# A change to a kernel

A Trainium2 kernel in raw Bass. Each change is traced through the code before it is run; then its result is given, and at the end why.

## The inputs

From the reference program:

~~~python
D_MODEL = 1024
BATCH = 1
SEQ = 512
DEPTH = 1
D_SSM = 512
SSM_GROUP = 16
N_SSM_GROUPS = D_SSM // SSM_GROUP
SSM_STATE = 64
D_ATTN = 512
HEAD_DIM = 64
N_HEADS = D_ATTN // HEAD_DIM
D_MIX = D_SSM + D_ATTN
D_IN = D_SSM + 3 * D_ATTN
MOBA_BLOCK = 256
MOBA_TOPK = 3
Q_CHUNK = 32
N_BUCKETS = 32
MAX_DISTANCE = 128
N_MEM = 256
X_HEADS = 4
X_HEAD_DIM = 128
D_X = X_HEADS * X_HEAD_DIM
D_FF = 2816
CONV_W = 3
EPS = 1e-6
NEG = -1e30
kernel_name = 'hybrid_s5_moba_memxattn_convffn'
~~~

The reference program's inputs, by name, type and shape:

~~~text
x: float32 [1, 512, 1024]
mem: float32 [1, 256, 1024]
norm_mix: float32 [1, 1024]
w_in: float32 [1, 1024, 2048]
attn_qn: float32 [1, 64]
attn_kn: float32 [1, 64]
ssm_lam_re: float32 [1, 32, 64]
ssm_lam_im: float32 [1, 32, 64]
ssm_log_step: float32 [1, 32]
ssm_b_re: float32 [1, 32, 64, 16]
ssm_b_im: float32 [1, 32, 64, 16]
ssm_c_re: float32 [1, 32, 16, 64]
ssm_c_im: float32 [1, 32, 16, 64]
ssm_d: float32 [1, 512]
ssm_w_glu: float32 [1, 512, 512]
ssm_b_glu: float32 [1, 512]
gnorm_ssm: float32 [1, 512]
gnorm_attn: float32 [1, 512]
w_out: float32 [1, 1024, 1024]
rel_bias: float32 [32, 8]
norm_xattn: float32 [1, 1024]
norm_mem: float32 [1, 1024]
x_wq: float32 [1, 1024, 512]
x_wkv: float32 [1, 1024, 1024]
x_wo: float32 [1, 512, 1024]
x_qn: float32 [1, 128]
x_kn: float32 [1, 128]
norm_ffn: float32 [1, 1024]
ffn_w_up: float32 [1, 1024, 5632]
ffn_conv_w: float32 [1, 3, 1, 5632]
ffn_conv_b: float32 [1, 5632]
ffn_w_down: float32 [1, 2816, 1024]
~~~

## The kernel

This version passes the check below. Parts that the changes do not touch are left out, as marked.

~~~python
import math
from contextlib import ExitStack
import numpy as np
import concourse.bass as bass
from concourse import mybir
T = 512
TT = T // 128
D = 1024
KD = D // 128
DS = 512
G, CG, NS = 32, 16, 64
GP = G // 2
# ... lines 13 to 21 left out
L = 8
NC = T // L
QG = 8
NQ = G // QG
# ... lines 26 to 36 left out
U_SSM, U_Q, U_K, U_V, U_MK, U_MV = 0, 4, 8, 12, 16, 20
# ... lines 38 to 66 left out
def layer(nc, A, out):
    f32, f32r = mybir.dt.float32, mybir.dt.float32r
    ALU, ACT, AX = mybir.AluOpType, mybir.ActivationFunctionType, mybir.AxisListType
    scr_u = nc.dram_tensor("scr_u", (DS, L, NC), f32).ap()
# ... lines 71 to 73 left out
    with ctx:
        def sb(name, shape, dt=f32):
            return ctx.enter_context(nc.sbuf_tensor(name, shape, dt))
        def sem(name):
            return ctx.enter_context(nc.semaphore(name))
# ... lines 79 to 90 left out
        pw = sb("pw", [128, 2, GP, L + 1])
# ... lines 92 to 99 left out
        ps = sb("ps", [128, GP, L + 1])
# ... lines 101 to 110 left out
        w1 = region(2048, 2, 2, 512)
        bias = region(0, H, 512)
        R0 = 4096
        ca = region(R0, 2, 2, QP * (L + 1) * CG)
        kt = region(R0 + 3328, QG, 128)
        toep = region(R0 + 4352, QG, 128)
        ub = region(R0 + 5376, G, NC)
        zb = region(R0 + 7424, 2, QP, NC)
        dtmp = region(R0 + 7936, 4, QP, NC)
        ptmp = region(R0 + 8960, 2, 576)
        yb = region(R0 + 10112, 512)
        bmat = region(R0 + 10112, 2, GP, CG)
        yst = region(R0 + 10624, 512)
        cmat = region(R0 + 11136, 3, GP, CG)
        bb = region(R0 + 11904, 2, GP, CG)
        ptb = region(R0, 4, 512)
        yrow = region(R0 + 2048, TT, 512)
        mkrow = region(R0 + 4096, MT, 512)
        kxT = region(R0 + 5120, XH, M)
        yasq = region(R0 + 6144, 4, 128)
        yasum = region(R0 + 6656, TT, 128)
        hres = region(R0 + 7808, TT, D)
        hff_flat = region(0, FT * T)
        R1 = R0 + 12416
        uT = region(R1, NQ, T)
        xv = region(R1, MT, 512)
        yT = region(R0 + 5376, NQ, T)
        xt = region(0, KD, T)
        qk = region(R1 + 2048, TT, 512)
        sg = region(R1 + 2048, 4, 512)
        pt_far = region(R1 + 1024, 4, 256)
        gffn = region(0, D)
        xbc = qk[:, 2, :]
        x3row = region(R1 + 4096, 2, D)
        vrow = region(R1 + 4096, TT, 512)
        mrow = region(R1 + 4096, 2048)
        R2 = R1 + 6144
        w1p = [region(at, 2, 512) for at in (R0 + 2304, R2 + 2048, R2 + 3072, R0 + 2304)]
        turn_at = [region(at, GP, NC) for at in (R0 + 1152, R2)]
        qT = region(R2, 4, T)
        kT = region(R2 + 2048, 4, T)
        head_sq = {"q": pbuf, "k": kT}
        xr = region(R2, TT, D)
        cv = region(R2, 4, T)
        memT = mrow.rearrange("p (k t) -> p k t", k=KD)
        memr = region(R2 + 2048, MT, D)
# ... lines 157 to 162 stand in the diff
        par_in, gain_in = sem("par_in"), sem("gain_in")
        c_in, b_in = sem("c_in"), sem("b_in")
        bias_in, far_ok = sem("bias_in"), sem("far_ok")
        su0_out, su_out, u0_in, u_in = sem("su0_out"), sem("su_out"), sem("u0_in"), sem("u_in")
        t_in = [sem(f"t_in{q}") for q in range(NQ)]
        sy_out = [sem(f"sy_out{q}") for q in range(NQ)]
        y_in = [sem(f"y_in{q}") for q in range(NQ)]
        h_in, gffn_in = sem("h_in"), sem("gffn_in")
        out_done = sem("out_done")
        ident_ok, zero_ok, ones_ok = sem("ident_ok"), sem("zero_ok"), sem("ones_ok")
        half_ok, sums_ok = sem("half_ok"), sem("sums_ok")
        gq_ready = sem("gq_ready")
        dve_step, act_step, pool_step = sem("dve_step"), sem("act_step"), sem("pool_step")
        hi_done, lo_done = sem("hi_done"), sem("lo_done")
        unit_used = sem("unit_used")
        bank_full = [sem(f"bank_full{i}") for i in range(8)]
        bank_free = [sem(f"bank_free{i}") for i in range(8)]
        act_hi = sem("act_hi")
        sum_ready, t_ready, down_used = sem("sum_ready"), sem("t_ready"), sem("down_used")
        down_in = [sem(f"down_in{i}") for i in range(3)]
        stage_in, stage_out = sem("stage_in"), sem("stage_out")
        left_ready = sem("left_ready")
        h_hi, h_lo, dw_hi, dw_lo = sem("h_hi"), sem("h_lo"), sem("dw_hi"), sem("dw_lo")
        sq_done = sem("sq_done")
        ms_ready = sem("ms_ready")
        rs_ready, pow_ready = sem("rs_ready"), sem("pow_ready")
        xn_ready = sem("xn_ready")
        xr_ready, x2r_ready = sem("xr_ready"), sem("x2r_ready")
        lre_ready = sem("lre_ready")
        stp_ready, sa_ready, mag_ready = sem("stp_ready"), sem("sa_ready"), sem("mag_ready")
        ang_ready, sin_ready = sem("ang_ready"), sem("sin_ready")
        den_ready, turn_ready, ph_ready = sem("den_ready"), sem("turn_ready"), sem("ph_ready")
        w1p_ready, ca_ready = sem("w1p_ready"), sem("ca_ready")
        ab_ready, pw_ready = sem("ab_ready"), sem("pw_ready")
        mem_ready, zz_ready = sem("mem_ready"), sem("zz_ready")
        gelu_ready, glu_in, hb_ready = sem("gelu_ready"), sem("glu_in"), sem("hb_ready")
        y2_ready, ysq_ready, ysum_ready = sem("y2_ready"), sem("ysq_ready"), sem("ysum_ready")
        ym_ready = sem("ym_ready")
        logit_ready, pv_done = sem("logit_ready"), sem("pv_done")
        rl_ready, rlrow_ready, ya_ready = sem("rl_ready"), sem("rlrow_ready"), sem("ya_ready")
        yasq_ready, yasum_ready = sem("yasq_ready"), sem("yasum_ready")
        qr_ready = sem("qr_ready")
        conv_ready, gate_ready = sem("conv_ready"), sem("gate_ready")
        hff_ready, res_ready = sem("hff_ready"), sem("res_ready")
        cube_sq, cube_ready, cube_tanh, half_ready = (sem(n) for n in ("cube_sq", "cube_ready", "cube_tanh", "half_ready"))
        QXT_BANK, XO_BANK, W_BANK = (0, 1, 2, 0), (1, 0, 1, 7), (2, 1, 2, 0, 2, 1, 3, 2)
# ... lines 209 to 212 left out
        def plan():
            use(4, "xb")
# ... lines 215 to 265 left out
        DONE = {U_SSM + 3: "u3"}
        DONE.update({U_Q + 3: "q3", U_K + 3: "k3", U_V + 3: "v3", U_MK + 3: "mk1", U_MV + 3: "mv1",
# ... lines 268 to 283 left out
        def read(eng, name, r=0):
            bank, n = uses[name]
            eng.wait_ge(bank_full[bank], r + (n + 1))
            return pb[bank]
        def drained(ins, name):
            ins.then_inc(bank_free[uses[name][0]], 1)
        def after_drain(eng, name, r=0):
            bank, n = uses[name]
            eng.wait_ge(bank_free[bank], r + (n + 1))
# ... lines 293 to 299 left out
        def pt_evac(eng, copy, s):
# ... lines 301 to 309 left out
            if s != SS_AT:
                drained(ins, f"pt{s}")
            return p
        def xp_evac(eng, copy, s):
# ... lines 314 to 319 left out
            drained(copy(ptb[:, s % 2, 0:M], read(eng, f"xp{s}")[:, 0:M]), f"xp{s}")
        def to_tokens(a):
            return a.rearrange("p (k i) -> p i k", i=L)
# ... lines 323 to 330 left out
        def chunk_src(c, r=0):
            u = 2 * c
            if u < U_MK:
                p, j = (u - U_Q) // 4, (u - U_Q) // 2 % 2
# ... lines 335 to 380 left out
        def split_hi(act, u, r=0):
# ... lines 382 to 385 left out
            if g is None:
                ins = nc.scalar.activation(w_unit(u, 0), raw_unit(u), ACT.Copy)
            else:
                for k in range(2):
                    ins = nc.scalar.activation(w_unit(u, 0)[:, k, :], raw_unit(u)[:, k, :], ACT.Copy,
                                               scale=gcol[:, g + k:g + k + 1])
            ins.then_inc(hi_done, 1)
        def split_lo(dve, u, r=0):
            dve.wait_ge(hi_done, r * 4 + (u + 1))
            g = unit_gain(u)
            if g is None:
                ins = nc.vector.tensor_tensor(w_unit(u, 1), raw_unit(u), w_unit(u, 0).bitcast(f32), ALU.subtract)
            else:
                for k in range(2):
                    ins = nc.vector.scalar_tensor_tensor(
# ... lines 401 to 456 left out
            EVC[n] = at
            at += k
        sq = sb("sq", [128, at])
        ms = sb("ms", [128, at])
        rs = sb("rs", [128, at])
        rt = sb("rt", [128, 2, 32])
        def ev(t, name):
            return t[:, EVC[name]:EVC[name] + EV[EVN[name]][1]]
        junk = qk[:, 0:2, :].rearrange("p a b -> p (a b)")
        junk_late = region(R1 + 1024, 1024)
        sqr_x = region(R0 + 6144, 2, 512)
        mhalf = sb("mhalf", [128, 32])
        hbglu = sb("hbglu", [128, 4])
        n_sq = [0]
        def row_square(act, event, t, row):
            if n_sq[0] > 0:
                act.wait_ge(sq_done, n_sq[0])
            n_sq[0] += 1
            c = EVC[event] + t
            to = {"x": junk, "me": junk}.get(event[0:2], junk_late)
            nc.scalar.activation(to[:, 0:row.shape[1]], row, ACT.Square, accum_out=sq[:, c:c + 1])\
                .then_inc(sq_done, 1)
        block = ctx.enter_context(nc.Block())
        @block.sync
        def _(sync):
            def piece_load(i):
                k, n = PIECES[i]
                sync.dma_start(xt[:, k:k + n, :],
                               A["xt"][k * 128:(k + n) * 128, :].rearrange("(k p) t -> p k t", p=128))\
                    .then_inc(piece_in[i] if i else x0_in, 16)
                sync.dma_start(piece_raw(k, n).rearrange("p (k n) -> p k n", k=n), w_in[:, k:k + n, 0:DS])\
                    .then_inc(piece_in[i], 16)
            def x_load(t):
                sync.dma_start(xr[:, t, :], A["x"][0, t * 128:(t + 1) * 128, :]).then_inc(x_in[t], 16)
            sync.dma_start(first[:, :], A["first"]).then_inc(par_in, 16)
            for i in range(len(PIECES)):
                piece_load(i)
            sync.dma_start(bmat.rearrange("p i a c -> p (i a c)"), A["ssm_b"]).then_inc(b_in, 16)
            for t in range(TT):
                x_load(t)
            load_chunk(sync, 2)
            sync.dma_start(cmat[:, 0:2].rearrange("p i a c -> p (i a c)"), A["ssm_c"]).then_inc(c_in, 16)
            load_chunk(sync, 3)
            sync.dma_start(cols[:, :], A["cols"]).then_inc(gain_in, 16)
            sync.wait_ge(sq_done, TT)
# ... lines 502 to 508 stand in the diff
                v = scr_u.rearrange("(g c) i k -> i c g k", c=CG)
                for d in range(L):
                    sync.dma_start(ub[d * CG:(d + 1) * CG, groups, :], v[L - 1 - d][:, groups, :]).then_inc(done, 16)
            def t_load(q):
                after_drain(sync, f"ka{q}")
                after_drain(sync, f"kb{q}")
                if q == 0:
                    sync.wait_ge(zero_ok, 1)
                else:
                    read(sync, f"yo{q - 1}")
                for d in range(L):
                    sync.dma_start(toep[d * CG:(d + 1) * CG, :, (L - 1 - d) * CG:],
                                   kt[0:CG, :, 0:(d + 1) * CG]).then_inc(t_in[q], 16)
            def y_write(q):
                after_drain(sync, f"yo{q}")
                sync.dma_start(scr_y[q].rearrange("p g k -> p (g k)"), yb).then_inc(sy_out[q], 16)
            def y_back(q):
                sync.wait_ge(sy_out[q], 16)
                if q >= 1:
                    sync.wait_ge(zz_ready, q)
                v = scr_y[q].rearrange("(j c) g k -> g c j k", c=CG)
                for g in range(QG):
                    sync.dma_start(yst[g * CG:(g + 1) * CG, :].rearrange("p (j k) -> p j k", j=L), v[g])\
                        .then_inc(y_in[q], 16)
            u_write(0)
            sync.wait_ge(su0_out, 16)
            u_read(slice(0, QG), u0_in)
            for q in range(1, NQ):
                u_write(q)
            sync.dma_start(memT, A["memt"].rearrange("(k p) t -> p k t", p=128)).then_inc(memt_in, 16)
            sync.wait_ge(su_out, 16 * (NQ - 1))
            u_read(slice(QG, G), u_in)
            t_load(0)
            def bias_load():
                after_drain(sync, f"vi{NQ - 1}")
                sync.dma_start(bias[:, :, 256:512], A["bias"].rearrange("p (h n) -> p h n", h=H)).then_inc(bias_in, 16)
            for q in range(NQ - 1):
                if q == 2:
                    load_chunk(sync, 10)
                y_write(q)
                t_load(q + 1)
                if q == 2:
                    bias_load()
                y_back(q)
            load_chunk(sync, 11)
# ... lines 554 to 610 left out
        def _(pool):
# ... lines 612 to 697 left out
            def w1p_table(q):
                o = [view(w1p[q][:, i, :], QP, L, CG) for i in range(2)]
                table(q, L, bb[:, 0], bc[:, 0], bc[:, 1], o, ALU.add).then_inc(w1p_ready, 1)
                pool.wait_ge(w1p_ready, q + 1)
            def ca_table(q):
                if q >= 2:
                    after_drain(pool, f"yo{q - 2}")
                o = [view(ca[:, q % 2, i, :], QP, L + 1, CG) for i in range(2)]
                table(q, L + 1, cmat[:, 0], bc[:, 2], cmat[:, 2], o, ALU.subtract).then_inc(ca_ready, 1)
# ... lines 707 to 741 left out
            nc.gpsimd.tensor_scalar_mul(sg[:, 2, :], uT[:, 3, :], 0.5).then_inc(half_ready, 1)
# ... lines 743 to 789 left out
        def _(act):
            n_step = [0]
            def link(ins):
                n_step[0] += 1
                ins.then_inc(act_step, 1)
                act.wait_ge(act_step, n_step[0])
            def A_(o, i, f, **k):
                return nc.scalar.activation(o, i, f, **k)
            def inv_root(name):
                act.wait_ge(ms_ready, EVN[name] + 1)
                w = EV[EVN[name]][1]
                link(A_(rt[:, 0, 0:w], ev(ms, name), ACT.Ln))
                A_(ev(rs, name), rt[:, 0, 0:w], ACT.Exp, scale=-0.5).then_inc(rs_ready, 1)
            def piece_hi(i):
                k, n = PIECES[i]
                def w_hi():
                    act.wait_ge(piece_in[i], 32 if i else 16)
                    A_(piece_w(0, k, n), piece_raw(k, n), ACT.Copy).then_inc(k_hi if k + n - 1 in (0, 2) else hi_done, 1)
                if i > 0:
                    w_hi()
                else:
                    act.wait_ge(x0_in, 16)
                for d in range(k, k + n):
                    ins = A_(xs[:, 0, d, :], xt[:, d, :], ACT.Copy, scale=nmix[:, d:d + 1])
                ins.then_inc(u_hi, 1)
                if i == 0:
                    w_hi()
            def x_square(t):
                act.wait_ge(x_in[t], 16)
                row_square(act, "x", t, xr[:, t, :])
            act.wait_ge(par_in, 16)
            A_(sp[:, 2, :], lam[:, 2 * GP:3 * GP], ACT.Exp).then_inc(stp_ready, 1)
            act.wait_ge(sa_ready, 1)
            A_(sp[:, 5, :], sp[:, 3, :], ACT.Exp)
            A_(sp[:, 6, :], sp[:, 3, :], ACT.Exp, scale=float(L)).then_inc(mag_ready, 1)
            for i in range(4):
                piece_hi(i)
            act.wait_ge(ang_ready, 1)
            A_(sp[:, 8, :], sp[:, 7, :], ACT.Sin)
            A_(sp[:, 10, :], sp[:, 7, :], ACT.Sin, scale=0.5).then_inc(sin_ready, 1)
            piece_hi(4)
            piece_hi(5)
            for t in range(TT):
                x_square(t)
            split_hi(act, U_Q)
# ... lines 835 to 840 stand in the diff
            for t in range(MT):
                row_square(act, "mem", t, memr[:, t, :])
            act.wait_ge(gain_in, 16)
            c = COL["attn_qn"]
            A_(gq[:, :], gcol[:, c:c + 1], ACT.Copy, scale=HD ** -0.5).then_inc(gq_ready, 1)
            def evac(name, dst, src=lambda p: p[:, :]):
                drained(A_(dst, src(read(act, name)), ACT.Copy), name)
            def weights_in(q):
                if q >= 2:
                    read(act, f"vi{q - 2}")
                evac(f"w1r{q}", w1[:, q % 2, 0, :])
                evac(f"w1i{q}", w1[:, q % 2, 1, :])
            def kernels_in(q):
                if q >= 1:
                    act.wait_ge(t_in[q - 1], 16 * L)
                for b, n in enumerate("ab"):
                    p = read(act, f"k{n}{q}")
                    for a in range(QP):
                        last = A_(kt[0:CG, 2 * a + b, :], p[32 * a:32 * a + CG, 0:128], ACT.Copy)
                    drained(last, f"k{n}{q}")
            def y_out(q):
                if q >= 1:
                    act.wait_ge(sy_out[q - 1], 16)
                for b, n in enumerate("eo"):
                    drained(A_(yb.rearrange("p (a b k) -> p a b k", b=2, k=NC)[:, :, b, :],
                               read(act, f"y{n}{q}")[:, 0:QP * NC].rearrange("p (a k) -> p a k", a=QP), ACT.Copy),
                            f"y{n}{q}")
            def rows(name, dst, tiles=range(TT)):
                for t in tiles:
                    c = EVC["x"] + t
                    p = read(act, f"{name}{t}")
                    ins = A_(dst[:, t, :], p[:, :], ACT.Copy, scale=rs[:, c:c + 1])
                    if name in head_sq:
                        ins = A_(head_sq[name][:, t, :], p[:, :], ACT.Square, scale=rs[:, c:c + 1])
                    drained(ins, f"{name}{t}")
            def m_hi(i):
                if i == 0:
                    act.wait_ge(memt_in, 16)
                for k in (2 * i, 2 * i + 1):
                    c = COL["norm_mem"] + k
                    A_(bs[:, 0, k * M:(k + 1) * M], memT[:, k, :], ACT.Copy, scale=gcol[:, c:c + 1]).then_inc(act_hi, 1)
            def qt_evac(t):
                p = read(act, f"qt{t}")[:, :].rearrange("p (a b) -> p a b", a=4)
                drained(A_(qT[:, :, t * 128:(t + 1) * 128], p, ACT.Copy, scale=gq[:, 0:1]), f"qt{t}")
            def kt_evac(t):
                c = COL["attn_kn"]
                drained(A_(kT[:, :, t * 128:(t + 1) * 128], read(act, f"kt{t}")[:, :].rearrange("p (a b) -> p a b", a=4),
                           ACT.Copy, scale=gcol[:, c:c + 1]), f"kt{t}")
            def gelu(q):
                act.wait_ge(zz_ready, q + 1)
                A_(to_tokens(yT[:, q, :]), uT[:, q, :].rearrange("p (i k) -> p i k", i=L), ACT.Gelu_apprx_tanh)\
                    .then_inc(gelu_ready, 1)
            split_hi(act, 7)
            load_chunk(act, 4)
            weights_in(0)
            split_hi(act, 8)
            act.wait_ge(turn_ready, 1)
            A_(ph[:, 1], turn_at[1], ACT.Sin, scale=-2 * math.pi)
            A_(ph[:, 0], turn_at[0], ACT.Sin, scale=-2 * math.pi, bias=quart[:, 0:1]).then_inc(ph_ready, 1)
# ... lines 900 to 906 stand in the diff
            split_hi(act, 11)
            load_chunk(act, 6)
            y_out(0)
            weights_in(1)
            kernels_in(1)
            split_hi(act, 12)
            load_chunk(act, 7)
            act.wait_ge(gq_ready, 1)
            qt_evac(0)
            split_hi(act, 13)
            for t in range(1, TT):
                qt_evac(t)
            y_out(1)
            rows("k", qk, (0, 1))
            split_hi(act, 14)
            weights_in(2)
            rows("k", qk, (2, 3))
            kernels_in(2)
            split_hi(act, 15)
            load_chunk(act, 8)
            split_hi(act, 16)
            for i in range(4):
                m_hi(i)
            split_hi(act, 17)
            load_chunk(act, 9)
            y_out(2)
            weights_in(3)
            split_hi(act, 18)
            rows("v", vrow, (0,))
            kernels_in(3)
            for t in range(1, TT):
                rows("v", vrow, (t,))
                kt_evac(t - 1)
            split_hi(act, 19)
            kt_evac(TT - 1)
            split_hi(act, 20)
            for q in range(3):
                gelu(q)
            split_hi(act, 21)
            y_out(3)
            def mem_rows(name, dst, t):
                c = EVC["mem"] + t
                drained(A_(dst[:, t, :], read(act, f"{name}{t}")[:, :], ACT.Copy, scale=rs[:, c:c + 1]), f"{name}{t}")
            def tile_hi(name, dst):
                A_(dst, read(act, name)[:, :].rearrange("p (a n) -> p a n", a=4), ACT.Copy).then_inc(act_hi, 1)
            def ya_square(t):
# ... lines 953 to 957 left out
            def ya_hi(t):
                after_drain(act, f"pv{t}")
                A_(xs[:, 0, 4:8, t * 128:(t + 1) * 128], yrow[:, t, :].rearrange("p (a n) -> p a n", a=4), ACT.Copy)\
                    .then_inc(act_hi, 1)
            def factors_in(t):
                drained(A_(yrow[:, t, :], read(act, f"rl{t}")[:, :], ACT.Copy), f"rl{t}")
            def kx_in(i):
                drained(A_(kxT[:, 2 * i:2 * i + 2, :].rearrange("p h m -> p (h m)"), read(act, f"kx{i}")[:, :],
                           ACT.Copy, scale=gcol[:, COL["x_kn"]:COL["x_kn"] + 1]), f"kx{i}")
            def probabilities(s):
# ... lines 968 to 972 left out
                drained(A_(pbuf[:, s % 4, 0:n], p[:, 0:n], ACT.Exp, scale=-1.0, bias=nmx[:, s:s + 1],
# ... lines 974 to 979 left out
            for s in range(TT * H):
                if s % 2 == 1:
                    pt_evac(act, lambda o, i: A_(o, i, ACT.Copy), s - 1)
# ... lines 983 to 987 left out
                if s in GLU_AT:
# ... lines 989 to 991 left out
                    drained(A_(sg[:, m, :], read(act, f"z{m}")[:, :], ACT.Tanh, scale=0.5, bias=hbglu[:, m:m + 1]), f"z{m}")
                if s - 2 in GLU_AT:
# ... lines 994 to 996 left out
                    A_(xs[:, 0, c, :], yT[:, c, :], ACT.Copy, scale=gcol[:, g:g + 1]).then_inc(act_hi, 1)
# ... lines 998 to 1000 left out
                if s == 4:
                    act.wait_ge(zz_ready, NQ)
                    A_(sg[:, 3, :], uT[:, 3, :], ACT.Square).then_inc(cube_sq, 1)
# ... lines 1004 to 1037 left out
            def qx_rows(t):
                c = EVC["x2"] + t
                p = read(act, f"qx{t}")
                A_(qk[:, t, :], p[:, :], ACT.Copy, scale=rs[:, c:c + 1])
                if t >= 2:
                    act.wait_ge(ms_ready, EVN[f"qx{t - 2}"] + 1)
                drained(A_(sqr_x[:, t % 2, :], p[:, :], ACT.Square, scale=rs[:, c:c + 1]), f"qx{t}")
# ... lines 1045 to 1048 left out
            def x_probabilities(s):
# ... lines 1050 to 1056 left out
                link(A_(nmx[:, 48 + s:49 + s], nmx[:, 32 + s:33 + s], ACT.Copy, scale=rs[:, c:c + 1]))
                drained(A_(pbuf[:, s % 2, 0:M], p[:, 0:M], ACT.Exp, scale=rs[:, c:c + 1], bias=nmx[:, 48 + s:49 + s],
                           accum_out=lsum[:, 32 + s:33 + s]), f"xs{s}")
            x_probabilities(0)
            for s in range(TT * XH):
                if s % 2 == 1:
                    xp_evac(act, lambda o, i: A_(o, i, ACT.Copy), s - 1)
# ... lines 1064 to 1099 left out
            def down_hi(g):
                act.wait_ge(down_in[g % 3], landed(g))
                for n, (x, w, src) in enumerate(w_pieces(g)):
                    if g >= 2:
                        slot_used(act, g - 2, x + w - 1)
                    A_(w_block(g, 0)[:, x * 512:(x + w) * 512], src, ACT.Copy).then_inc(dw_hi, 1)
            def hidden_hi(g):
# ... lines 1107 to 1112 left out
                for x, w, src in h_pieces(g):
                    ins = A_(h_block(g, 0)[:, x * 256:(x + w) * 256], src, ACT.Copy)
# ... lines 1115 to 1125 left out
        def _(dve):
# ... lines 1127 to 1132 left out
            def tt(o, a, b, op):
                return V.tensor_tensor(o, a, b, op)
# ... lines 1135 to 1210 left out
            def turn_step():
                link(V.tensor_scalar_mul(c(19), c(7), L / (2 * math.pi)))
# ... lines 1213 to 1219 left out
            ta, tb, tc = turn_at[0], turn_at[1], ph[:, 0]
            def turns(step):
                if step == 0:
                    tt(ta, c(21).unsqueeze(2).to_broadcast(shape), steps, ALU.mult)
                    link(tt(tb, c(22).unsqueeze(2).to_broadcast(shape), steps, ALU.mult))
                if step == 1:
                    link(tt(tc, ta, tb, ALU.add))
                    link(V.tensor_scalar_add(tc, tc, MAGIC))
                if step == 2:
                    link(stt(tc, tc, MAGIC, ta, ALU.subtract, ALU.subtract))
                    link(tt(tb, tb, tc, ALU.subtract))
                if step == 3:
                    link(ts(tb, tb, 0.4999999, -0.4999999, ALU.min, ALU.max))
                    stt(ta, tb, -1.0, tb, ALU.mult, ALU.max).then_inc(turn_ready, 1)
            dve.wait_ge(par_in, 16)
            V.tensor_scalar_min(c(11), lam[:, 0:GP], -1e-4).then_inc(lre_ready, 1)
            for i in range(4):
                piece_lo(i)
            dve.wait_ge(lre_ready, 1)
            tt(c(12), c(11), c(11), ALU.mult)
            link(tt(c(23), lam[:, GP:2 * GP], lam[:, GP:2 * GP], ALU.mult))
            link(tt(c(12), c(12), c(23), ALU.add))
            V.reciprocal(c(12), c(12)).then_inc(den_ready, 1)
            dve.wait_ge(ang_ready, 1)
            turn_step()
            piece_lo(4)
            piece_lo(5)
            dve.wait_ge(ab_ready, 1)
            for m in (1, 2, 4):
                t = [turn_at[0][:, :, i * 4:i * 4 + m] for i in range(4)]
                b = [pw[:, i, :, m:m + 1].to_broadcast([128, GP, m]) for i in range(2)]
                a = [pw[:, i, :, 1:1 + m] for i in range(2)]
                tt(t[0], a[0], b[0], ALU.mult)
                tt(t[1], a[1], b[1], ALU.mult)
                tt(t[2], a[0], b[1], ALU.mult)
                link(tt(t[3], a[1], b[0], ALU.mult))
                tt(pw[:, 0, :, m + 1:2 * m + 1], t[0], t[1], ALU.subtract)
                last = tt(pw[:, 1, :, m + 1:2 * m + 1], t[2], t[3], ALU.add)
                if m < 4:
                    link(last)
                else:
                    last.then_inc(pw_ready, 1)
            dve.wait_ge(sq_done, TT)
            mean_sq("x")
            dve.wait_ge(pw_ready, 1)
# ... lines 1265 to 1280 stand in the diff
            split_lo(dve, U_Q + 3)
            turns(3)
            dve.wait_ge(sq_done, TT + MT)
            mean_sq("mem")
            split_lo(dve, 8)
            def m_lo(i):
                if i == 0:
                    dve.wait_ge(memt_in, 16)
                for k in (2 * i, 2 * i + 1):
                    cc, at = COL["norm_mem"] + k, slice(k * M, (k + 1) * M)
                    lo_of(memT[:, k, :], bs[:, 0, at], bs[:, 1, at], gcol[:, cc:cc + 1])
            def scan(q):
                if q == 0:
                    dve.wait_ge(ph_ready, 1)
                else:
                    after_drain(dve, f"vi{q - 1}")
                    read(dve, f"yo{q - 1}")
                co, si = (ph[:, i, q * QP:(q + 1) * QP, :] for i in range(2))
                n = QP * NC
                def quad(bank, half):
                    return bank[:, half * n:(half + 1) * n].rearrange("p (g k) -> p g k", g=QP)
                br, bi = read(dve, f"vr{q}"), read(dve, f"vi{q}")
                r0, r1, i0, i1 = quad(br, 0), quad(br, 1), quad(bi, 0), quad(bi, 1)
                tt(r1, r0, co, ALU.mult)
                tt(dtmp[:, 0], i0, si, ALU.mult)
                tt(dtmp[:, 1], r0, si, ALU.mult)
                link(tt(i0, i0, co, ALU.mult))
                tt(r1, r1, dtmp[:, 0], ALU.add)
                link(tt(i0, i0, dtmp[:, 1], ALU.subtract))
                for g in range(QP):
                    decay = sp[:, 6, q * QP + g:q * QP + g + 1].to_broadcast([128, NC])
                    V.tensor_tensor_scan(i1[:, g, :], decay, r1[:, g, :], 0.0, ALU.mult, ALU.add)
                    last = V.tensor_tensor_scan(r0[:, g, :], decay, i0[:, g, :], 0.0, ALU.mult, ALU.add)
                link(last)
                tt(r1, i1, co, ALU.mult)
                tt(dtmp[:, 2], r0, si, ALU.mult)
                tt(dtmp[:, 3], r0, co, ALU.mult)
                link(tt(i1, i1, si, ALU.mult))
                drained(tt(zb[:, 0], r1, dtmp[:, 2], ALU.subtract), f"vr{q}")
                drained(tt(zb[:, 1], i1, dtmp[:, 3], ALU.add), f"vi{q}")
            def skip_in(q):
                dve.wait_ge(y_in[q], 16 * QG)
                g = gcol[:, COL["ssm_d"] + q:COL["ssm_d"] + q + 1]
                stt(uT[:, q, :], uT[:, q, :], g, yst, ALU.mult, ALU.add).then_inc(zz_ready, 1)
            def transposed(pre, dst, gain, scale, tiles=range(TT)):
                for t in tiles:
                    p = read(dve, f"{pre}{t}")
                    drained(ts(dst[:, :, t * 128:(t + 1) * 128], p[:, :].rearrange("p (a b) -> p a b", a=4),
                               gcol[:, COL[gain]:COL[gain] + 1], scale, ALU.mult, ALU.mult), f"{pre}{t}")
            scan(0)
            split_lo(dve, 9)
# ... lines 1332 to 1339 stand in the diff
            V.tensor_scalar_mul(hbglu[:, :], gcol[:, b:b + 4], 0.5).then_inc(hb_ready, 1)
            root("mem", mem_ready)
            split_lo(dve, 13)
            skip_in(0)
            head_event("k", qk, (0, 1), H, "k", False)
            split_lo(dve, 14)
            head_event("k", qk, (2, 3), H, "k")
            scan(2)
            for i in range(4):
                m_lo(i)
            split_lo(dve, 15)
            split_lo(dve, 16)
            head_rows("k", qk, range(TT), H, HD)
            skip_in(1)
            split_lo(dve, 17)
            split_lo(dve, 18)
            scan(3)
            split_lo(dve, 19)
            skip_in(2)
            split_lo(dve, 20)
            dve.wait_ge(bias_in, 16)
            dve.wait_ge(far_ok, 1)
            def normalise(bank, l0, heads, width, t):
                p = read(dve, bank)
                link(V.reciprocal(rl[:, 0:heads], lsum[:, l0:l0 + heads]))
                drained(tt(yrow[:, t, :].rearrange("p (h n) -> p h n", h=heads),
                           p[:, :].rearrange("p (h n) -> p h n", h=heads),
                           rl[:, 0:heads].unsqueeze(2).to_broadcast([128, heads, width]), ALU.mult), bank)
                after_drain(dve, bank)
            def tile_lo(name, hi, lo, last=True):
                ins = lo_of(read(dve, name)[:, :].rearrange("p (a n) -> p a n", a=4), hi, lo)
                drained(ins, name)
            def ya_scale(t):
                p = read(dve, f"pv{t}")
                after_drain(dve, f"rl{t}")
                drained(tt(yrow[:, t, :], p[:, :], yrow[:, t, :], ALU.mult), f"pv{t}")
            def ya_lo(t):
                at = slice(t * 128, (t + 1) * 128)
                lo_of(yrow[:, t, :].rearrange("p (a n) -> p a n", a=4), xs[:, 0, 4:8, at], xs[:, 1, 4:8, at])\
                    .then_inc(ya_ready, 1)
            def inverse_sums(t):
                after_drain(dve, f"sc{H * t + H - 1}")
                V.reciprocal(rl[:, H * t:H * t + H], lsum[:, H * t:H * t + H]).then_inc(rl_ready, 1)
            def residual(name, t, half, factor=1.0):
                o = hres[:, t, half * 512:(half + 1) * 512]
                drained(stt(o, read(dve, name)[:, :], factor, o, ALU.mult, ALU.add), name)
# ... lines 1386 to 1396 left out
            for s in range(TT * H):
# ... lines 1398 to 1404 left out
                if s == SS_AT:
                    drained(V.tensor_copy(ev(sq, "ss"), p[:, 384:384 + TT]), f"pt{SS_AT}")
# ... lines 1407 to 1414 left out
                if s == 5:
                    dve.wait_ge(cube_sq, 1)
                    stt(sg[:, 3, :], sg[:, 3, :], 1.0 / GELU_B, uT[:, 3, :], ALU.add, ALU.mult).then_inc(cube_ready, 1)
# ... lines 1418 to 1420 left out
                    by_step = lambda a: a.rearrange("p (i k) -> p i k", i=L)
                    stt(to_tokens(yT[:, 3, :]), by_step(sg[:, 3, :]), 1.0, by_step(sg[:, 2, :]), ALU.add, ALU.mult)\
# ... lines 1423 to 1457 left out
            drained(V.tensor_copy(ev(sq, "ya"), p[:, 0:TT]), "sa")
# ... lines 1459 to 1564 left out
            def up_round(i, last=False):
                for j in range(4):
# ... lines 1567 to 1573 left out
                    drained(stt(o[:, 2:], p[:, 0:T - 2], tap[0], o[:, 2:], ALU.mult, ALU.add), f"f{j}")
# ... lines 1575 to 1597 left out
            def product_out(x, t):
# ... lines 1599 to 1603 left out
                drained(ins, f"e{x}{t}")
# ... lines 1605 to 1638 left out
        def _(pe):
# ... lines 1640 to 1652 left out
                p = fill(pe, name) if j == 0 else pb[uses[name][0]]
                for k in range(2):
                    kk = 2 * j + k
                    last = mm3(p[:, :], act_tile(0, kk, t), act_tile(1, kk, t), w_unit(u, 0)[:, k, :],
                               w_unit(u, 1)[:, k, :], kk == 0, kk == 2 * units - 1)
                if j == units - 1:
                    filled(last, name)
                elif t == tiles - 1:
                    last.then_inc(unit_used, 1)
            x_tile = lambda part, k, t: xs[:, part, k, t * 128:(t + 1) * 128]
            m_tile = lambda part, k, t: bs[:, part, k * M + t * 128:k * M + (t + 1) * 128]
            o_tile = lambda part, k, t: bs[:, part, k * 512 + t * 128:k * 512 + (t + 1) * 128]
            def proj_tile(u, u0, pre, t):
                rows_tile(u, u0, 4, x_tile, t, TT, f"{pre}{t}")
            def proj(u, u0, pre):
                for t in range(TT):
                    proj_tile(u, u0, pre, t)
            def mk_tile(n):
                rows_tile(U_MK + n // MT, U_MK, 4, m_tile, n % MT, MT, f"mk{n % MT}")
            def mv_tile(n):
                rows_tile(U_MV + n // MT, U_MV, 4, m_tile, n % MT, MT, f"mv{n % MT}")
            pe.wait_ge(ident_ok, 1)
            def token_factors(name, event):
                p = fill(pe, name)
                for t in range(TT):
                    cc = EVC[event] + t
                    last = tr(p[:, t * 128:(t + 1) * 128], rs[:, cc:cc + 1].to_broadcast([128, 128]))
                filled(last, name)
            for i in range(8):
                mm(pb[7][:, 0:128], ident[:, :], ident[:, :])
            def u_pass(m, k, n):
                w = [piece_w(part, k, 1)[:, m * 128:(m + 1) * 128] for part in range(2)]
                lh, rh = ((w[0], xs[:, 0, k, :]), (w[0], xs[:, 1, k, :]), (w[1], xs[:, 0, k, :]))[n]
                return nc.tensor.matmul(pb[uses[f"u{m}"][0]][:, :], lh, rh, start=k == 0 and n == 0,
                                        stop=k == KD - 1 and n == 2)
            for i, (k0, n) in enumerate(PIECES):
                if i == 0:
                    pe.wait_ge(u_hi, 1)
                    pe.wait_ge(k_hi, 1)
                    for m in range(4):
                        fill(pe, f"u{m}")
                        u_pass(m, 0, 0)
                pe.wait_ge(u_lo, i + 1)
                for k in range(k0, k0 + n):
                    for m in range(4):
                        for a in range(1 if k == 0 else 0, 3):
# ... lines 1699 to 1707 stand in the diff
            def weights_in(q):
                pe.wait_ge(w1p_ready, q + 1)
                for i, n in enumerate("ri"):
                    p = fill(pe, f"w1{n}{q}")
                    for g in range(QP):
                        last = tr(p[:, g * 128:(g + 1) * 128], w1p[q][:, i, g * 128:(g + 1) * 128])
                    filled(last, f"w1{n}{q}")
            def kernels_in(q):
                pe.wait_ge(ca_ready, q + 1)
                p = [fill(pe, f"k{n}{q}") for n in "ab"]
                for part in range(2):
                    for a in range(QP):
                        at = slice(a * (L + 1) * CG, a * (L + 1) * CG + L * CG)
                        for b in range(2):
                            rows = slice(b * NS, (b + 1) * NS)
                            last = mm(p[b][32 * a:32 * a + CG, 0:128], bb[rows, part, q * QP + a, :],
                                      ca[rows, q % 2, part, at], part == 0, part == 1)
                            if a == QP - 1 and part == 1:
                                filled(last, f"k{'ab'[b]}{q}")
            def states_in(q):
                pe.wait_ge(u_in if q else u0_in, 16 * L)
                after_drain(pe, f"w1r{q}")
                after_drain(pe, f"w1i{q}")
                for i, n in enumerate("ri"):
                    p = fill(pe, f"v{n}{q}")
                    for g in range(QG):
                        rows, gp = slice(g % 2 * NS, g % 2 * NS + NS), g // 2
                        last = mm(p[rows, gp * NC:(gp + 1) * NC],
                                  w1[:, q % 2, i, gp * 128 + g % 2 * NS:gp * 128 + g % 2 * NS + NS],
                                  ub[:, q * QG + g, :])
                    filled(last, f"v{n}{q}")
            def outputs(q):
                pe.wait_ge(t_in[q], 16 * L)
                after_drain(pe, f"vr{q}")
                after_drain(pe, f"vi{q}")
                p = [fill(pe, f"y{n}{q}") for n in "eo"]
                for a in range(QP):
                    for b in range(2):
                        for c in range(2):
                            half = slice(c * 64, c * 64 + 64)
                            mm(p[b][half, a * NC:(a + 1) * NC], toep[:, 2 * a + b, half], ub[:, q * QG + 2 * a + b, :],
                               a == 0, False)
                for a in range(QP):
                    at = (a * (L + 1) + 1) * CG
                    for part in range(2):
                        for c in range(2):
                            half = slice(c * 64, c * 64 + 64)
                            for b in range(2):
# ... lines 1756 to 1767 left out
            proj(5, U_Q, "q")
            weights_in(0)
            for t in range(TT):
                proj_tile(6, U_Q, "q", t)
# ... lines 1772 to 1775 left out
            proj(7, U_Q, "q")
            proj(8, U_K, "k")
# ... lines 1778 to 1780 left out
            for t in range(TT):
                proj_tile(9, U_K, "k", t)
                if t == 0:
                    states_in(1)
            for t in range(TT):
                head_transposes("qt", 0, qk, t)
                proj_tile(10, U_K, "k", t)
            outputs(1)
            proj(11, U_K, "k")
            weights_in(2)
            kernels_in(2)
            for t in range(TT):
                proj_tile(12, U_V, "v", t)
                if t == 0:
                    states_in(2)
            for t in range(TT):
                proj_tile(13, U_V, "v", t)
            for t in range(TT):
                proj_tile(14, U_V, "v", t)
# ... lines 1800 to 1802 left out
            for t in range(TT):
                proj_tile(15, U_V, "v", t)
# ... lines 1805 to 2122 left out
~~~

## The check

Each version is built for the chip and then run in the instruction-level simulator with its race detector on. The run must end, and the outputs must be finite and agree with the reference within bounds. A version can fail by a data race, a semaphore race, a deadlock, NaN or inf, wrong values, a read of memory that it has not written, or a refusal by the build. The simulator fills memory that was never written with NaN and refuses most reads of bytes that still belong to an earlier tile.

## Change 1, to the kernel above

~~~diff
--- before.py
+++ after.py
@@ -157,6 +157,7 @@
         pb = [ctx.enter_context(nc.psum_tensor(f"pb{i}", [128, 512], f32)) for i in range(8)]
         raw_in = [sem("raw_in0"), sem("raw_in1")]
         piece_in = [sem(f"piece_in{i}") for i in range(len(PIECES))]
+        u_ready = sem("u_ready")
         k_hi, u_hi, u_lo, x0_in = sem("k_hi"), sem("u_hi"), sem("u_lo"), sem("x0_in")
         x_in = [sem(f"x_in{t}") for t in range(TT)]
         mem_in, memt_in = sem("mem_in"), sem("memt_in")
@@ -502,7 +503,7 @@
             for t in range(MT):
                 sync.dma_start(memr[:, t, :], A["mem"][0, t * 128:(t + 1) * 128, :]).then_inc(mem_in, 16)
             def u_write(q):
-                after_drain(sync, f"u{q}")
+                sync.wait_ge(u_ready, q + 1)
                 sync.dma_start(scr_u[q * 128:(q + 1) * 128].rearrange("p i k -> p (i k)"), uT[:, q, :])\
                     .then_inc(su_out if q else su0_out, 16)
             def u_read(groups, done):
@@ -835,6 +836,8 @@
             split_hi(act, U_Q + 1)
             by_step = lambda a: a.rearrange("p (k i) -> p i k", i=L)
             steps_first = lambda a: a.rearrange("p (i k) -> p i k", i=L)
+            for m in range(4):
+                drained(A_(steps_first(uT[:, m, :]), by_step(read(act, f"u{m}")[:, :]), ACT.Copy), f"u{m}")
             drained(A_(steps_first(xbc), by_step(read(act, "xb")[:, :]), ACT.Copy), "xb")
             split_hi(act, U_Q + 2)
             act.wait_ge(mem_in, 16 * MT)
@@ -900,7 +903,7 @@
             kernels_in(0)
             load_chunk(act, 5)
             split_hi(act, 9)
-            after_drain(act, "u3")
+            act.wait_ge(u_ready, 4)
             rows("q", qk)
             split_hi(act, 10)
             inv_root("q")
@@ -1265,16 +1268,15 @@
             turns(0)
             root("x", xr_ready)
             split_lo(dve, U_Q)
-            def u_evac(m):
-                by_step = lambda a: a.rearrange("p (k i) -> p i k", i=L)
-                steps_first = lambda a: a.rearrange("p (i k) -> p i k", i=L)
-                p = read(dve, f"u{m}")
+            def u_scale(m):
+                after_drain(dve, f"u{m}")
                 if m == 0:
                     after_drain(dve, "xb")
-                drained(tt(steps_first(uT[:, m, :]), by_step(p[:, :]), steps_first(xbc), ALU.mult), f"u{m}")
-            for m in range(4):
-                u_evac(m)
+                tt(uT[:, m, :], uT[:, m, :], xbc, ALU.mult).then_inc(u_ready, 1)
+            u_scale(0)
             turns(1)
+            for m in range(1, 4):
+                u_scale(m)
             split_lo(dve, U_Q + 1)
             split_lo(dve, U_Q + 2)
             turns(2)
@@ -1332,8 +1334,8 @@
             head_event("q", qk, range(TT), H, "q")
             split_lo(dve, 10)
             head_rows("q", qk, range(TT), H, HD)
+            scan(1)
             split_lo(dve, 11)
-            scan(1)
             split_lo(dve, 12)
             dve.wait_ge(gain_in, 16)
             b = COL["ssm_b_glu"]
@@ -1699,9 +1701,6 @@
                             last = u_pass(m, k, a)
                         if k == KD - 1:
                             filled(last, f"u{m}")
-                            if m == 1:
-                                pe.wait_ge(xr_ready, 1)
-                                token_factors("xb", "x")
                 if k0 + n in (2, 4, 6):
                     last.then_inc(unit_used, 1)
             proj(4, U_Q, "q")
~~~

### Trace

1. The diff, in its order:
 - Hunk 1 adds the semaphore `u_ready`.
 - Hunk 2: on the sync queue `u_write(q)` waits `u_ready >= q + 1` in place of the drain of `u{q}`. It touches uT and scr_u.
 - Hunk 3: ScalarE gains four copies of PSUM u0..u3 into uT, each a drain, in front of the copy of `xb` into xbc.
 - Hunk 4: ScalarE waits `u_ready >= 4` before `rows("q", qk)`, in place of the drain of u3.
 - Hunk 5: VectorE's `u_evac` (PSUM times xbc into uT) becomes `u_scale` (uT times xbc in place). `turns(1)` moves between u_scale(0) and u_scale(1..3).
 - Hunk 6: `scan(1)` moves ahead of `split_lo(dve, 11)`.
 - Hunk 7: TensorE loses `pe.wait_ge(xr_ready, 1)` and `token_factors("xb", "x")`.

2. Hunks 1 and 2. `u_ready` is incremented once per u_scale(m), in the order m = 0, 1, 2, 3, by VectorE only. u_write(0) waits 1, u_write(1) waits 2, and u_write(3) waits 4. Could 2 be reached before the second multiply ends? One engine with a strict FIFO posts each increment at completion of its own instruction, so a value of q + 1 covers block q. The final uT is the multiplied one, and that is what the wait covers. No fault here.

3. Hunk 3. The copy is `A_(steps_first(uT[:, m, :]), by_step(read(act, f"u{m}")[:, :]), ACT.Copy)`. `steps_first` views 512 columns as (i=8, k=64) and `by_step` reorders source columns k*8+i to (i, k); both are [128, 8, 64]. This is the same pair of views that `u_evac` used, so uT has the same layout. ScalarE may read PSUM and write SBUF by the Trainium skill's PSUM page. `read` waits on `bank_full` and `drained` raises `bank_free` for that use, one drain per u bank, as before. The views are now defined just above the loop. The u copies themselves can run, since `filled(last, f"u{m}")` remains at k == KD - 1.

4. Hunk 5, first operands. `tt(uT[:, m, :], uT[:, m, :], xbc, ALU.mult)` has two SBUF inputs, both starting at partition 0, and an exact in-place output. Who writes uT before it? ScalarE does, and `after_drain(dve, f"u{m}")` waits for the copy's completion. Who writes xbc? ScalarE does, through `drained(A_(steps_first(xbc), by_step(read(act, "xb")[:, :]), ACT.Copy), "xb")`, and `after_drain(dve, "xb")` at m == 0 covers all four. xbc and uT are both in the (i, k) order, so the product would be right elementwise. Everything then hangs on `xb` being filled.

5. Who fills `xb`? In the version before, TensorE did so inside the piece loop: at k = 7, after m = 1 was filled, it waited `xr_ready >= 1` and called `token_factors("xb", "x")`. That function runs `p = fill(pe, name)`, four transposes of `rs[:, cc:cc + 1].to_broadcast([128, 128])` and `filled(last, name)`. Hunk 7 takes away those three lines and no added line calls `token_factors` with this name.
 Could an unseen part, such as the lines after `outputs`, already have a call? The passing code would then fill use `xb` twice, while each use has one number n in `uses` and one drain; a second fill would put `bank_full` one ahead of every later use of that bank. The passing version therefore had this one fill, and the hunk offsets (+1, +3, +3, +2, +2) leave no room for an unprinted addition.

6. What does the reader do then? `plan()` begins with `use(4, "xb")`, so the use is bank 4, n = 0. `read(act, "xb")` is `eng.wait_ge(bank_full[4], 1)`. For TensorE, the piece loop now fills u0..u3, then goes on to `proj(4, U_Q, "q")`. Can another tenant of bank 4 raise `bank_full[4]` to 1 instead? Its number would be n = 1 or more, and a refill needs the previous use's drain, `bank_free[4] >= 1`. The only instruction giving that first increment is the ScalarE copy of xb, which sits behind `bank_full[4] >= 1`. The body of `fill` is in left-out lines, but its protocol is fixed by `after_drain`'s count n + 1. So bank 4 is closed in a cycle: the copy waits for a fill, and any later fill waits for the copy.

7. Follow the stall. ScalarE copies u0..u3, then stops on bank 4, before `split_hi(act, U_Q + 2)`, the mem squares and all later work. VectorE runs `root("x", xr_ready)` and `split_lo(dve, U_Q)`, then u_scale(0) passes the drain of u0 and stops at `after_drain(dve, "xb")`, which wants `bank_free[4] >= 1`. `u_ready` stays 0, so the sync queue stops in u_write(0). TensorE stops soon after: `split_lo(dve, U_Q + 1)` is behind u_scale, so the second unit's low half never arrives, and unit 6 has no high half. The block's end cannot be reached.

8. Might the removal of the wait on `xr_ready` matter alone? No: its companion, the transposes of rs, left with it, and the u matmuls do not read rs.

9. Hunk 4. Before, the drain of u3 meant xbc had been read by the last `u_evac`, so `rows("q", qk)` could overwrite qk[:, 2]. Now u3's drain is ScalarE's copy, while VectorE's multiply reads xbc later; `u_ready >= 4` covers all four multiplies. Ordered properly.

10. scan(1) needs v banks filled by `states_in(1)`, issued by TensorE after the first tile of unit 9, and `yo0`; neither uses the low half of unit 11, which TensorE first reads at `proj(11, U_K, "k")`. ScalarE's `weights_in(1)` follows `split_hi(act, 11)`, which reads raw data and not the low half. No new cycle is seen in the printed lines.

11. Weighing. The uT rewrite, the new semaphore and the moved scan close. The missing producer of `xb` is met on every schedule, before any output is written, and leaves ScalarE, VectorE and the sync queue waiting for ever. The forecast is a deadlock; the one opening is a left-out fill, which the counts in step 5 speak against.

Verdict before the run: it deadlocks (chance of passing: 4 in 100).

### Result

The version deadlocked.

~~~text
DeadlockException: Deadlock detected!
simulate(): machine quiescent with 50 timeline(s) still parked — deadlock:
  core 0 I-1977: parked on SemWait { wait: SyncWait { sync_type: semaphore, id: 168, ant_name: Some("bank_free4"), wait_mode: sem_ge_imm, wait_value: Some(1), wait_reg: None }, receive_overhead_ns: 7 }
  core 0 I-3599: parked on SemWait { wait: SyncWait { sync_type: semaphore, id: 154, ant_name: Some("lo_done"), wait_mode: sem_ge_imm, wait_value: Some(6), wait_reg: None }, receive_overhead_ns: 29 }
[cut]
~~~

## Trying a fix

Step 5 found this fault. `bank_free4` at 1 is the drain of `xb`, likely step 7's VectorE wait; TensorE wants `lo_done` 6, from `split_lo(dve, U_Q + 1)`. The list is cut. The repair supplies the fill, after all u fills, with its `xr_ready` wait.

~~~diff
--- before.py
+++ after.py
@@ -1704,4 +1704,6 @@
                 if k0 + n in (2, 4, 6):
                     last.then_inc(unit_used, 1)
+            pe.wait_ge(xr_ready, 1)
+            token_factors("xb", "x")
             proj(4, U_Q, "q")
             def weights_in(q):
~~~

The fill gives `bank_full[4]` its first count, so ScalarE drains `xb` and the multiplies run. It precedes every other fill of bank 4, which keeps bank 4 in its planned order, and `xr_ready` orders the reads of `rs`. `root("x", xr_ready)` needs no u drain, so the wait adds no visible cycle. The risks are a left-out user of uT's bytes before the earlier ScalarE copies, and the moved `scan(1)`, the second hidden by the first deadlock. Passing is likelier than not. Chance of passing: 84 in 100.

The patched version passed the check.

The run confirms that the missing fill was the whole fault: with it back at a later place, hunks 1 to 6 and the rest of the kernel pass together, though no hunk was tested alone and the patched version was not run on a chip. That the new place keeps the order of bank 4 and adds no cycle rests partly on left-out lines, the rest of `plan()` and the body of `root`; the pass bears it out. The patch cures the fault. `proj(4, U_Q, "q")` stands behind `xr_ready`, as it did before the change, while the u matmuls stay free of it. The old place, inside the piece loop, would also supply the fill, with the last passes of u2 and u3 behind that wait.

## Why change 1 failed

The rule comes from the code: a wait needs an increment that some instruction will make. Before the change the fill stood in TensorE's piece loop, behind `pe.wait_ge(xr_ready, 1)`, so the reader of `xb` and the waiters on its drain had their producer. Hunk 7 took the fill away and put none elsewhere. A chip would hang likewise; the Trainium skill's page on debugging hangs names an unsatisfiable set of semaphore waits as a cause. Not run on a chip.

The trace in hindsight. The forecast was right, and step 5 decided it. Steps 6 and 7 name the wait that the message prints.

Step 5 argued about unseen lines from hunk offsets, and step 6 about `fill`, whose body is left out; the deadlock, and its end once the fill was back, bear both out. The list of offsets in step 5 leaves out one: hunks 2 to 7 start at +1, +1, +3, +3, +2 and +2, which does not alter its argument. Steps 9 and 10 agree with the pass of the patched version.

To carry over. When a change removes or moves lines that fill PSUM, check for every named use still read or waited on that a fill of that name remains.
